# A change to a kernel

A Trainium2 kernel in Tile. Each change is traced through the code before it is run; then its result is given, and at the end why.

## The inputs

From the reference program:

~~~python
D_MODEL = 1024
BATCH = 1
SEQ = 512
DEPTH = 2
DEC_BATCH = 8
DEC_SEQ = 8
PAST_LEN = 4096
PAGE_SIZE = 128
N_MIXERS = 2
N_HGRN = (DEPTH + 1) // 2
N_S5 = DEPTH // 2
HG_HEAD_DIM = 128
HG_HEADS = D_MODEL // HG_HEAD_DIM
HG_QK_SCALE = HG_HEAD_DIM ** -0.5
CHUNK = 16
S5_GROUP = 16
S5_GROUPS = D_MODEL // S5_GROUP
S5_STATE = 64
D_FF = -(-8 * D_MODEL // (3 * 256)) * 256
PLE_DIM = 256
ALPHA = (2 * DEPTH) ** 0.25
BETA = (8 * DEPTH) ** -0.25
LN_EPS = 1e-5
RMS_EPS = 1e-6
kernel_name = 'hgrn2_s5_hybrid_decoder_step'
~~~

The reference program's inputs, by name, type and shape:

~~~text
x_prompt: float32 [1, 512, 1024]
x_sample: float32 [8, 8, 1024]
state_hgrn: float32 [1, 8, 8, 128, 128]
state_s5_re: float32 [1, 8, 64, 64]
state_s5_im: float32 [1, 8, 64, 64]
p_prompt: float32 [2, 1, 512, 256]
p_sample: float32 [2, 8, 8, 256]
hg_w_in: float32 [1, 1024, 4096]
hg_lower_bounds: float32 [1, 1024]
hg_gnorm_w: float32 [1, 128]
hg_w_out: float32 [1, 1024, 1024]
s5_a_re: float32 [1, 64, 64]
s5_a_im: float32 [1, 64, 64]
s5_b_re: float32 [1, 64, 64, 16]
s5_b_im: float32 [1, 64, 64, 16]
s5_c_re: float32 [1, 64, 16, 64]
s5_c_im: float32 [1, 64, 16, 64]
s5_d: float32 [1, 1024]
s5_log_step: float32 [1, 64]
s5_w_glu: float32 [1, 1024, 2048]
ln_mix_w: float32 [2, 1024]
ln_mix_b: float32 [2, 1024]
ffn_w_gate_up: float32 [2, 1024, 5632]
ffn_w_down: float32 [2, 2816, 1024]
ln_ffn_w: float32 [2, 1024]
ln_ffn_b: float32 [2, 1024]
ple_w_proj: float32 [2, 256, 1024]
ple_w_gate: float32 [2, 1024, 1024]
ple_norm_w: float32 [2, 1024]
~~~

## The kernel

This version passes the check below. Parts that the changes do not touch are left out, as marked.

~~~python
import math
from contextlib import ExitStack, contextmanager
import concourse.bass as bass
import concourse.tile as tile
from concourse import mybir
from concourse._compat import with_exitstack
FP32 = mybir.dt.float32
FP32R = mybir.dt.float32r
BF16 = mybir.dt.bfloat16
U32 = mybir.dt.uint32
ACT = mybir.ActivationFunctionType
OP = mybir.AluOpType
D = 1024
KD = D // 128
T = 576
NB = 288
NP = 512
H = 8
DFF = 2816
NF = DFF // 128
CHUNKS = [list(range(0, 8)), list(range(8, 16)), list(range(16, 22))]
ALPHA = 4.0 ** 0.25
QK = 128 ** -0.5
LN_EPS = 1e-5
RMS_EPS = 1e-6
NG = 64
BLOCKS = [[(0, 224), (512, 576)], [(224, 512)]]
KA = 28
R_W = 5
R_RAW = 2
LOAD_MM = 12
SPLIT_MM = 5
LOAD_S5 = 30
SPLIT_S5 = 14
SCAN_STEPS = 14
OCT = 7
ZFIRST = 4
LNEXP = "natural_log_exp_and_others"
# ... lines 39 to 74 left out
def ple_proj_order(i):
    return [("ple_w_proj", i, k, m * 128) for m in range(KD) for k in range(2)]
def ffn_order():
    out = []
    for c, fs in enumerate(CHUNKS):
        for j, f in enumerate(fs):
            out.append(("up", c, f))
            if j == 0 and c:
                out.append(("down", c - 1, None))
    out.append(("down", len(CHUNKS) - 1, None))
    return out
N_SLOTS = len(weight_order()) // 8
@with_exitstack
def hybrid_decoder_kernel(ctx: ExitStack, tc: tile.TileContext, a: dict):
    nc = tc.nc
    ctx.enter_context(tc.manual_schedule())
    const = ctx.enter_context(tc.tile_pool(name="const", bufs=1))
    xp = ctx.enter_context(tc.tile_pool(name="xp", bufs=1))
    wp = ctx.enter_context(tc.tile_pool(name="wp", bufs=1))
    psum = ctx.enter_context(tc.tile_pool(name="psum", bufs=1, space=bass.MemoryType.PSUM))
    def bank(tag, bufs):
        return psum.tile([128, 512], FP32, tag=tag, name=tag, bufs=bufs)
    def mm_bank():
        return bank("mm", 4)
    def tr_bank():
        return bank("tr", 2)
    cst = const.tile([128, 352], FP32, name="cst")
# ... lines 102 to 106 left out
    vec = const.tile([128, 11, KD], FP32, name="vec")
    nc.sync.dma_start(vec, a["vec"])
    eps = const.tile([128, 4], FP32, name="eps")
# ... lines 110 to 113 left out
    EPS_LN, EPS_RMS, ONE, ZERO = (eps[:, i:i + 1] for i in range(4))
    ones = {}
    for n in (128, 512, 1024):
        ones[n] = const.tile([128, 128], FP32, name=f"ones{n}")
        nc.vector.memset(ones[n], 1.0 / n)
    sgn = const.tile([128, 2], FP32, name="sgn")
# ... lines 120 to 123 left out
    SGN, NSG = sgn[:, 0:1], sgn[:, 1:2]
    xf_t = xp.tile([128, KD * T], FP32, name="xf")
    xf = xf_t.rearrange("p (b k c) -> p b k c", b=2, k=KD)
    xfh = xf_t.rearrange("p (k c) -> p k c", k=KD)
    XH, XL = {}, {}
    def block_tiles(kind, dtype, tiles, blk):
        tiles[blk] = XS[0].tile([128, KD, NB], dtype, tag=f"{kind}{blk}", name=f"{kind}{blk}")
        return tiles[blk]
    XS = []
    def act(out, in_, func, bias=None, scale=1.0):
        nc.scalar.activation(out, in_, func, bias=ZERO if bias is None else bias, scale=scale)
    def copy(out, in_):
        nc.scalar.activation(out, in_, ACT.Copy)
    def tt(out, x, y, op, eng=None):
        (eng or nc.vector).tensor_tensor(out, x, y, op=op)
    def stt(out, x, s, y, op0, op1):
        nc.vector.scalar_tensor_tensor(out, x, s, y, op0=op0, op1=op1)
    def f32(ap):
        return ap.bitcast(FP32)
    raw_t, hi_t, lo_t, owner = {}, {}, {}, {}
# ... lines 144 to 147 left out
    def w_dma():
        i = st["dma"]
        if i >= N_SLOTS:
            return
        st["dma"] += 1
        raw_t[i] = wp.tile([128, 1024], FP32, tag="wraw", name="wraw", bufs=R_RAW)
        st["queue"].dma_start(raw_t[i], a["w"][i])
        loaded[i] = st["t"]
    def w_conv(force=False):
# ... lines 157 to 167 left out
        pool, _, bufs, _ = rings[n]
# ... lines 169 to 172 left out
        hi_t[i] = pool.tile([128, 1024], FP32R, tag="whi" + n, name="whi", bufs=bufs)
        lo_t[i] = pool.tile([128, 1024], FP32R, tag="wlo" + n, name="wlo", bufs=bufs)
# ... lines 175 to 179 left out
    def passed(n):
        st["t"] += n
        w_conv()
    @contextmanager
    def more_weights(bufs, limit):
        with tc.tile_pool(name="wx", bufs=bufs) as pool:
            rings["ext"] = [pool, bufs, bufs, limit]
            yield
            assert pos["freed"] >= limit
            del rings["ext"]
    pos = {"i": 0, "freed": 0}
    def take(n):
        p = pos["i"]
        pos["i"] += n
        return p
    def w_ap(p, width=128):
        s, o = divmod(p, 8)
        while s not in hi_t:
            w_conv(True)
        return hi_t[s][:, o * 128:o * 128 + width], lo_t[s][:, o * 128:o * 128 + width]
    def free_to(p):
        while (pos["freed"] + 1) * 8 <= p:
            n = owner.pop(pos["freed"])
            pos["freed"] += 1
            rings[n][1] += 1
    def mm3(out, whi, wlo, rhi, rlo, start, stop):
        nc.tensor.matmul(out, whi, rhi, start=start, stop=False)
        nc.tensor.matmul(out, whi, rlo, start=False, stop=False)
        nc.tensor.matmul(out, wlo, rhi, start=False, stop=stop)
        passed(1)
    def unit(out, p, ks, rh, rl, blk, first=True, last=True):
        n = len(ks)
        for j, k in enumerate(ks):
            hi, lo = w_ap(p + j)
            mm3(out, hi, lo, rh(k, blk), rl(k, blk), first and j == 0, last and j == n - 1)
            yield
    later, tails, slow = [], {}, []
    def after(n, blk, fn):
        later.append([n, blk, fn])
    def tick():
        for it in list(later):
            it[0] -= 1
            if it[0] <= 0:
                later.remove(it)
                it[2]()
        for b in list(tails):
            step(tails[b])
    def settle(blk):
        for it in list(later):
            if it[1] == blk:
                later.remove(it)
                it[2]()
        if blk in tails:
            run(tails.pop(blk))
    def go(g):
        for n, _ in enumerate(g):
            if n % 2:
                tick()
    def run(g):
        for _ in g:
            pass
    def step(g, n=1):
        for _ in range(n):
            if next(g, StopIteration) is StopIteration:
                return False
        return True
    def cols(blk):
        return slice(blk * NB, blk * NB + NB)
    def x_hi(k, blk):
        return XH[blk][:, k, :]
    def x_lo(k, blk):
        return XL[blk][:, k, :]
    class LayerNorm:
        def __init__(self, pool, blk, w, b, permute):
            self.pool, self.blk, self.w, self.b, self.permute = pool, blk, w, b, permute
            self.cs = None
        def t(self, tag, bufs=2):
            return self.pool.tile([128, NB], FP32, tag=tag, name=tag, bufs=bufs)
        def y(self, m):
            return xf[:, self.blk, m, :]
# ... lines 260 to 273 left out
        def start(self):
            tails[self.blk] = self.tail()
            step(tails[self.blk])
# ... lines 277 to 327 left out
        def rest(self, m):
            hi = XH[self.blk][:, m, :]
            tt(XL[self.blk][:, m, :], self.y(m), f32(hi), OP.subtract, nc.gpsimd if m % 2 else None)
    def hgrn():
        es = ExitStack()
        hp = es.enter_context(tc.tile_pool(name="hp", bufs=1))
# ... lines 334 to 336 left out
        for l in (16, 32, 64, 128):
            segm[l] = hp.tile([128, T], BF16, name=f"seg{l}")
# ... lines 339 to 342 left out
        for i in range(2):
            t1 = hp.tile([128, 4, 128], FP32, name=f"att{i}")
            nc.gpsimd.memset(t1, 0.0)
            att_sb.append(t1)
            t2 = hp.tile([128, 64], FP32, name=f"ats{i}")
            nc.gpsimd.memset(t2, 0.0)
            ats_sb.append(t2)
        lbt = hp.tile([128, 5, KD], FP32, name="lbt")
# ... lines 351 to 357 left out
        def t576(tag, bufs=1):
            return hp.tile([128, T], FP32, tag=tag, name=tag, bufs=bufs)
        V = {}
        hd = {}
        def two_units(p, ks=range(KD)):
            pss = []
            for blk in range(2):
                ps = mm_bank()
                pss.append(ps)
                yield from unit(ps[:, :NB], p, list(ks), lambda k, b: xhih[:, k, cols(b)],
                                lambda k, b: xloh[:, k, cols(b)], blk)
            free_to(p + 8)
            hd["ps"] = pss
        def proj(h):
            if h % 2 == 0:
                p = take(16)
                V[h // 2] = hp.tile([128, 5, 256], FP32, tag="V", name="V", bufs=2)
# ... lines 375 to 390 left out
            L = t576("L")
# ... lines 392 to 402 left out
            qg = hp.tile([128, 2, T], FP32, tag="qg", name="qg", bufs=2)
# ... lines 404 to 412 left out
            KL = hp.tile([128, 768], FP32, tag="KL", name="KL")
# ... lines 414 to 425 left out
            QH, KH = t576("QH"), t576("KH")
            QL = hp.tile([128, 768], FP32, tag="QL", name="QL")
# ... lines 428 to 455 left out
            S0 = hp.tile([128, 8, 128], FP32, tag="S0", name="S0", bufs=2)
            nc.sync.dma_start(S0, a["s0"][h])
            d.update(KH=KH, QH=QH, KL=KL, QL=QL, K2=K2, Q2=Q2, E2=E2, gs=gs, S0=S0)
            yield
        def scan(h):
# ... lines 461 to 463 left out
            kT = hp.tile([128, 5, 128], FP32, tag="kT", name="kT")
# ... lines 465 to 492 left out
            S = hp.tile([128, 4, 128], FP32, tag="S", name="S")
            copy(S[:, 0, :], ps[:, 0:128])
            for j in range(1, 4):
                stt(S[:, j, :], S[:, j - 1, :], E2[:, j * 128 + 127:j * 128 + 128], ps[:, j * 128:j * 128 + 128],
                    OP.mult, OP.add)
            nc.sync.dma_start(a["hgp"][h], S[:, 3, :])
            vm = hp.tile([128, 8, 128], FP32, tag="vm", name="vm")
            nc.gpsimd.tensor_tensor(vm[64:128], Vh[64:128, 4:5, :].to_broadcast([64, 8, 128]),
# ... lines 501 to 519 left out
            So = hp.tile([128, 8, 128], FP32, tag="So", name="So")
            for half in range(2):
# ... lines 522 to 527 left out
                yield
            nc.sync.dma_start(a["hgs"][h], So)
            r = t576("r")
            for blk in range(2):
                ps = tr_bank()
                nc.tensor.matmul(ps[:, :NB], ones[128], sq[:, blk * NB:blk * NB + NB], start=True, stop=True)
                c = slice(blk * NB, blk * NB + NB)
                act(r[:, c], ps[:, :NB], ACT.Ln, bias=EPS_RMS)
            act(r, r, ACT.Exp, scale=-0.5)
# ... lines 537 to 544 left out
        for h in range(H):
            total = 88 if h % 2 == 0 else 48
            n = done = 0
            for _ in proj(h):
                n += 1
                while g is not None and done < (n - 8) * SCAN_STEPS / (total - 10):
                    step(g)
                    done += 1
            if g is not None:
                run(g)
            g = scan(h)
        xq.close()
        XS.append(ctx.enter_context(tc.tile_pool(name="xs", bufs=1, side="right")))
        for b in range(2):
# ... lines 559 to 563 left out
    def split_head(m):
        for b in range(2):
            n = 0
            for t0, t1 in BLOCKS[b]:
                o, c = xfh[:, m, t0:t1], slice(n, n + t1 - t0)
                n += t1 - t0
                copy(XH[b][:, m, c], o)
                tt(XL[b][:, m, c], o, f32(XH[b][:, m, c]), OP.subtract)
    def residual(m, blk, ps):
        y = xf[:, blk, m, :]
        stt(y, y, ALPHA, ps, OP.mult, OP.add)
    norm_pool = []
    def open_norm(w, b, permute):
        cm = tc.tile_pool(name="lnp", bufs=2, side="right")
        norm_pool.append(cm)
        pool = cm.__enter__()
        return [LayerNorm(pool, blk, w, b, permute) for blk in range(2)]
    def close_norm():
        norm_pool.pop().__exit__(None, None, None)
    def mix_out():
        es, g = hgrn()
        p0 = take(64)
        held = []
        for m in range(4):
            ps = mm_bank()
            held.append(ps)
            for _ in unit(ps[:, :NB], p0 + m * 8, list(range(7)), x_hi, x_lo, 0, last=False):
                step(g)
        run(g)
        es.close()
        ln = open_norm(1, 2, False)
        split_head(7)
        for blk in range(2):
            n = 0
            for t0, t1 in BLOCKS[blk]:
                for m in range(0, KD, 4):
                    nc.sync.dma_start(xf[:, blk, m:m + 4, n:n + t1 - t0], a["xt"][:, m:m + 4, t0:t1])
                n += t1 - t0
        with more_weights(4, (p0 + 64) // 8):
            for blk in range(2):
                for m in range(KD):
                    if blk == 0 and m < 4:
                        ps = held[m]
                        run(unit(ps[:, :NB], p0 + m * 8 + 7, [7], x_hi, x_lo, 0, first=False))
                    else:
                        ps = mm_bank()
                        go(unit(ps[:, :NB], p0 + m * 8, list(range(KD)), x_hi, x_lo, blk))
# ... lines 611 to 614 left out
    def ffn(i, first, background=None, before_norm=None):
        es = ExitStack()
        fp = es.enter_context(tc.tile_pool(name="fp", bufs=2))
        es2 = ExitStack()
        bg = iter(())
        hhi, hlo = {}, {}
        def h_hi(f, blk):
            return hhi[f][:, cols(blk)]
        def h_lo(f, blk):
            return hlo[f][:, cols(blk)]
        def act_units(f, blk, psg, psu):
            c = cols(blk)
            if blk == 0:
                hhi[f] = fp.tile([128, T], FP32R, tag="hhi", name="hhi", bufs=10)
                hlo[f] = fp.tile([128, T], FP32R, tag="hlo", name="hlo", bufs=10)
            s = fp.tile([128, NB], FP32, tag="fs", name="fs", bufs=2)
            act(s, psg[:, :NB], ACT.Silu)
            tt(s, s, psu[:, :NB], OP.mult)
            copy(hhi[f][:, c], s)
            tt(hlo[f][:, c], s, f32(hhi[f][:, c]), OP.subtract)
        order = ffn_order()
        n = 0
        while n < len(order):
            kind, c, f = order[n]
            if kind == "up":
                fs = [f]
                p = pos["i"]
                if n == 0:
                    fs = CHUNKS[0][:first]
                    n += first - 1
                    es2.enter_context(more_weights(2 * first - R_W, p // 8 + 2 * first))
                take(16 * len(fs))
                for blk in range(2):
# ... lines 648 to 651 left out
                    for j, ff in enumerate(fs):
# ... lines 653 to 657 left out
                        if blk == 1:
                            free_to(p + 16 * j + 16)
                        step(bg, 2)
                if len(fs) > 1:
                    es2.close()
                    if background:
                        bg = background(es2)
            else:
                ks = CHUNKS[c]
                nk = len(ks)
                p = take(nk * KD)
                if c < len(CHUNKS) - 1:
                    for m in range(KD):
                        for blk in range(2):
                            ps = mm_bank()
                            go(unit(ps[:, :NB], p + m * nk, ks, h_hi, h_lo, blk))
                            y = xf[:, blk, m, :]
                            if c == 0:
                                residual(m, blk, ps[:, :NB])
                            else:
                                tt(y, y, ps[:, :NB], OP.add)
                            step(bg, 2)
                        free_to(p + m * nk + nk)
                else:
                    split = before_norm() if before_norm else None
                    ln = open_norm(5 + 2 * i, 6 + 2 * i, i == 0)
                    for blk in range(2):
                        for m in range(KD):
                            ps = mm_bank()
                            go(unit(ps[:, :NB], p + m * nk, ks, h_hi, h_lo, blk))
                            if blk == 1:
                                free_to(p + m * nk + nk)
                            y = xf[:, blk, m, :]
                            tt(y, y, ps[:, :NB], OP.add)
                            ln[blk].added(m)
# ... lines 693 to 695 left out
            if n == len(order) - 3:
                run(bg)
                es2.close()
                es2.enter_context(more_weights(2, (pos["i"] + 16 * 2 + len(CHUNKS[-1]) * KD) // 8))
        es2.close()
        es.close()
    def embeddings(i, pool):
        raw, hi, lo = (pool.tile([128, 2, T], d, tag=n, name=n)
                       for n, d in (("praw", FP32), ("phi", FP32R), ("plo", FP32R)))
        nc.gpsimd.dma_start(raw, a["p"][i])
        def split():
            for k in range(2):
                copy(hi[:, k], raw[:, k])
                tt(lo[:, k], raw[:, k], f32(hi[:, k]), OP.subtract)
        return (hi, lo), split
    def ple_proj(pj, pin):
        hi, lo = pin
        p = take(16)
        for m in range(KD):
            for blk in range(2):
                ps = mm_bank()
                run(unit(ps[:, :NB], p + 2 * m, [0, 1], lambda k, b: hi[:, k, cols(b)],
                         lambda k, b: lo[:, k, cols(b)], blk))
                copy(pj[:, m, cols(blk)], ps[:, :NB])
                yield
            free_to(p + 2 * m + 2)
    def ple_gate(i, pj, pp, order, emit, second=None):
        p = take(64)
        qs = [None, None]
        def gated(m, blk, ps):
            s = pp.tile([128, NB], FP32, tag="ps", name="ps", bufs=2)
            act(s, ps[:, :NB], ACT.Sigmoid)
            e = pj[:, m, cols(blk)]
            tt(e, e, s, OP.mult)
            if m == 0:
                qs[blk] = pp.tile([128, NB], FP32, tag="pq", name="pq", bufs=2)
                act(qs[blk], e, ACT.Square)
            else:
                sq = pp.tile([128, NB], FP32, tag="psq", name="psq", bufs=1)
                act(sq, e, ACT.Square)
                tt(qs[blk], qs[blk], sq, OP.add)
        def finish(blk, light=False):
            ps = tr_bank()
            nc.tensor.matmul(ps[:, :NB], ones[1024], qs[blk], start=True, stop=True)
            r = pp.tile([128, NB], FP32, tag="pr", name="pr", bufs=1)
# ... lines 741 to 745 left out
            for m in range(KD):
                e = pj[:, m, cols(blk)]
                if light:
                    act(e, e, ACT.Identity, scale=vec[:, 9 + i, m:m + 1])
                    tt(e, e, r, OP.mult, nc.gpsimd)
                else:
                    stt(e, e, vec[:, 9 + i, m:m + 1], r, OP.mult, OP.mult)
                tt(xf[:, blk, m, :], xf[:, blk, m, :], e, OP.add, nc.gpsimd if light or m % 2 else None)
                emit(m, blk)
                if light or m % 4 == 3:
                    yield
        def start(blk, light=False):
            tails[blk] = finish(blk, light)
            step(tails[blk])
        for blk, m in order:
            if m == 0:
# ... lines 762 to 772 left out
                after(3, 2, lambda: start(0))
        return start
    zw_d = nc.dram_tensor("zw_scratch", (128, NG, 128), FP32).ap()
    mg_d = nc.dram_tensor("mg_scratch", (128, NG, 128), FP32).ap()
    cl_d = nc.dram_tensor("cl_scratch", (128, NG, 128), FP32).ap()
    wt_d = nc.dram_tensor("wt_scratch", (8 * NG, 128), FP32).ap()
    u_d = nc.dram_tensor("u_scratch", (2, NG, 16, 8, 36), FP32).ap()
    y_d = nc.dram_tensor("y_scratch", (2, NG, 16, 8, 36), FP32).ap()
    lam8 = const.tile([128, 2, NG], FP32, name="lam8")
    ZL = const.tile([128, NG, 10], FP32, name="zl")
    def s5_prep(es):
        sp = es.enter_context(tc.tile_pool(name="sp", bufs=1))
        return s5_prep_steps(sp)
    def s5_prep_steps(sp):
        def s64(name):
            return sp.tile([128, NG], FP32, name=name)
        par = sp.tile([128, 3, NG], FP32, name="par")
        nc.gpsimd.dma_start(par, a["s5p"])
        are, aim = par[:, 0], par[:, 1]
        V = nc.vector
# ... lines 793 to 799 left out
        MAGIC = 12582912.0
# ... lines 801 to 814 left out
        lr = sp.tile([128, 9, NG], FP32, name="lr")
        li = sp.tile([128, 9, NG], FP32, name="li")
# ... lines 817 to 851 left out
        for half, (x, y) in enumerate(((cr, ci), (ci, cr))):
            hs = slice(64 * half, 64 * half + 64)
            V.tensor_copy(cA[hs], x[hs])
            V.tensor_copy(cB[hs], y[hs])
# ... lines 856 to 858 left out
        wri = sp.tile([128, 8, NG], FP32, tag="big", name="wri", bufs=2)
# ... lines 860 to 868 left out
        wts = sp.tile([128, 4, 128], FP32, tag="big", name="wts", bufs=2)
# ... lines 870 to 872 left out
        zt = sp.tile([16, 112], FP32, name="zt")
        V.memset(zt, 0.0)
        for s in range(1, 8):
            nc.gpsimd.dma_start(mg_d[16 * s:16 * s + 16, :, 0:16 * s],
                                zt[:, None, 0:16 * s].to_broadcast([16, NG, 16 * s]))
        yield
        sd = sp.tile([128, 16], FP32, name="sd")
        nc.gpsimd.dma_start(sd, a["s5d"])
        bst = []
        for j in range(3):
            t = sp.tile([128, 5, 16], FP32, name=f"bst{j}")
            V.memset(t, 0.0)
            bst.append(t)
        kt = {}
        ld, cls = {}, {}
        def load(b):
            bc = sp.tile([128, 4, 4, 16], FP32, tag="bc", name="bc", bufs=2)
            nc.sync.dma_start(bc, a["s5bc"][:, b])
            wr = sp.tile([128, 4, 2, 64], FP32, tag="wr", name="wr", bufs=2)
            nc.sync.dma_start(wr, bass.AP(tensor=wt_d.tensor, offset=wt_d.offset + 4 * b * 128,
                                          ap=[[NG * 128, 8], [0, 16], [1, 512]]))
            bt = sp.tile([128, 4, 2, 64], FP32, tag="bT", name="bT", bufs=2)
            sbt = a["s5bt"]
            nc.sync.dma_start(bt, bass.AP(tensor=sbt.tensor, offset=sbt.offset + b * 512,
                                          ap=[[0, 8], [NG * 128, 16], [1, 512]]))
            ld[b] = bc, wr, bt
        def coeffs(b):
            bc, wr, bt = ld[b]
            g = slice(4 * b, 4 * b + 4)
            t = sp.tile([128, 4, 16], FP32, tag="bt", name="bt")
            bs = bst[b % 3]
# ... lines 904 to 906 left out
            cl = sp.tile([128, 4, 9, 16], FP32, tag="cl", name="cl", bufs=3)
            ct = sp.tile([128, 4, 9, 16], FP32, tag="big", name="ct", bufs=2)
            sh = [128, 4, 9, 16]
            for dst, x, y in ((cl, bc[:, 2], lr), (ct, bc[:, 3], li)):
                tt(dst, x[:, :, None, :].to_broadcast(sh),
                   y[:, :, g].rearrange("p t g -> p g t")[:, :, :, None].to_broadcast(sh), OP.mult)
            tt(cl, cl, ct, OP.add)
            nc.gpsimd.dma_start(cl_d[:, g, :].rearrange("p g (t c) -> p g t c", t=8), cl[:, :, 1:9, :])
            cls[b] = cl
        def inputs(b):
            bc, wr, bt = ld.pop(b)
            g = slice(4 * b, 4 * b + 4)
            zw = sp.tile([128, 4, 2, 64], FP32, tag="zw", name="zw", bufs=1)
            z2 = sp.tile([128, 4, 2, 64], FP32, tag="big", name="z2", bufs=2)
            tt(zw, wr[:, :, 0:1, :].to_broadcast([128, 4, 2, 64]), bt, OP.mult)
            tt(z2[:, :, 0], wr[:, :, 1], bt[:, :, 1], OP.mult)
            tt(z2[:, :, 1], wr[:, :, 1], bt[:, :, 0], OP.mult)
            tt(zw[:, :, 0], zw[:, :, 0], z2[:, :, 0], OP.subtract)
            stt(zw[:, :, 1], zw[:, :, 1], -1.0, z2[:, :, 1], OP.mult, OP.subtract)
            nc.gpsimd.dma_start(zw_d[:, g, :], zw.rearrange("p g r k -> p g (r k)"))
        def lag_kernels(b):
            cl = cls.pop(b)
            half, bb = divmod(b, 8)
            if bb == 0:
                kt[half] = sp.tile([128, 8, 128], FP32, name="kt", tag="kt", bufs=2)
            ps = tr_bank()
            bf = bst[b % 3].rearrange("p g c -> p (g c)")
            for j in range(4):
                nc.tensor.matmul(ps[32 * j:32 * j + 32, 0:128], bf[:, 16 * j:16 * j + 32],
                                 cl[:, j, 0:8, :].rearrange("p t c -> p (t c)"), start=True, stop=True)
            copy(kt[half][:, bb, :], ps[:, 0:128])
            stt(kt[half][:, bb, 0:16], idpat, sd[:, b:b + 1], kt[half][:, bb, 0:16], OP.mult, OP.add)
        def toeplitz(half, s, j):
            dst = mg_d[16 * s:16 * s + 16].rearrange("c (b j) k -> c b j k", j=4)
            nc.gpsimd.dma_start(dst[:, half * 8:half * 8 + 8, j, 16 * s:128],
                                kt[half][32 * j:32 * j + 16, :, 0:128 - 16 * s])
# ... lines 943 to 962 left out
            if len(todo) % 4 == 0:
                yield
    U, HS = {}, {}
    def chunk_tiles(kind, tiles, blk):
        t = block_tiles(kind, FP32, {}, blk)
        tiles[blk] = t.rearrange("p k c -> p (k c)").rearrange("p (g k) -> p g k", k=36)
    def s5_emit(m, blk):
        nc.sync.dma_start(u_d[blk, 8 * m:8 * m + 8].rearrange("g c s k -> (g c) (s k)"), xf[:, blk, m, :])
        if m == 5:
            chunk_tiles("xh", U, blk)
        if m in (5, 7):
            g = slice(0, 32) if m == 5 else slice(32, 64)
            for s in range(8):
                nc.sync.dma_start(U[blk][16 * s:16 * s + 16, g], u_d[blk, g, :, s, :].rearrange("g c k -> c g k"))
    def products(w, o, x):
        ps = mm_bank()
        xo = x[:, 8 * o:8 * o + 8, :].rearrange("p g k -> p (g k)")
        for j in range(8):
            c = slice(36 * j, min(36 * j + 64, NB))
            for r in (0, 64):
                nc.tensor.matmul(ps[r:r + 64, c], w[:, j, r:r + 64], xo[:, c], start=True, stop=True)
                passed(0.2)
        return ps[:, :NB].rearrange("p (g k) -> p g k", k=36)
    def octet(pool, src, o, tag, bufs, eng=None):
        t = pool.tile([128, 8, 128], FP32, tag=tag, name=tag, bufs=bufs)
        (eng or nc.sync).dma_start(t, src[:, 8 * o:8 * o + 8, :])
        return t
    def z_part(blk, o, zw):
        v = products(zw, o, U[blk])
        g = slice(8 * o, 8 * o + 8)
        if blk == 0:
            copy(HS[0][:, g, 1:KA], v[:, :, 0:KA - 1])
            copy(ZL[:, g, 0:9], v[:, :, KA - 1:36])
        else:
            copy(HS[1][:, g, 1:36], v[:, :, 0:35])
            copy(ZL[:, g, 9:10], v[:, :, 35:36])
    def lag_part(blk, o, mg):
        v = products(mg, o, U[blk])
        copy(U[blk][:, 8 * o:8 * o + 8, :], v)
    def out_part(blk, o, cl, y_tile):
        v = products(cl, o, HS[blk])
        y = U[blk][:, 8 * o:8 * o + 8, :]
        tt(y, y, v, OP.add)
        if o % 4 == 0:
            stage["y"] = y_tile()
        act(stage["y"][:, 8 * (o % 4):8 * (o % 4) + 8, :], y, ACT.Gelu_apprx_tanh)
        if o % 4 == 3:
            g = slice(8 * (o - 3), 8 * (o + 1))
            for t in range(8):
                nc.sync.dma_start(y_d[blk, g, :, t, :].rearrange("g c k -> c g k"),
                                    stage["y"][16 * t:16 * t + 16])
    stage = {}
    def y_load(blk, m, pool):
        yt = pool.tile([128, NB], FP32, tag="yt", name="yt", bufs=3)
        nc.sync.dma_start(yt, y_d[blk, 8 * m:8 * m + 8].rearrange("g c s k -> (g c) (s k)"))
        yield
        if m == 0:
            block_tiles("xh", FP32R, XH, blk)
            block_tiles("xl", FP32R, XL, blk)
        copy(XH[blk][:, m, :], yt)
        tt(XL[blk][:, m, :], yt, f32(XH[blk][:, m, :]), OP.subtract, nc.gpsimd if m % 2 else None)
    def chunk_state(j):
        return HS[0][:, :, j] if j < KA else HS[1][:, :, j - KA]
    def advance(out, hj, z, n=None, work=None):
        def b(t):
            return t if n is None else t[:, :, None].to_broadcast([128, NG, n])
        sh = [128, NG] if n is None else [128, NG, n]
        m, c = work or [const.tile(sh, FP32, tag=t, name=t, bufs=2) for t in ("am", "ac")]
        lrb, lib = b(lam8[:, 0]), b(lam8[:, 1])
        tt(m, hj, lrb, OP.mult)
        tt(c[0:64], hj[64:128], lib[64:128], OP.mult)
        tt(c[64:128], hj[0:64], lib[0:64], OP.mult)
        tt(m, m, z, OP.add)
        tt(out, m, c, OP.add)
    def chunk_scan(j0, j1):
        for j in range(j0, j1):
            advance(chunk_state(j + 1), chunk_state(j), ZL[:, :, 0] if j + 1 == KA else chunk_state(j + 1))
            yield
    def layer0_to_1():
        right = ExitStack()
        pins = []
        def before_norm():
            pool = right.enter_context(tc.tile_pool(name="p0", bufs=1, side="right"))
            pin, split = embeddings(0, pool)
            pins.append(pin)
            return split
        ffn(0, 4, s5_prep, before_norm)
        left = ExitStack()
        pp = left.enter_context(tc.tile_pool(name="pp0", bufs=1))
        pj = pp.tile([128, KD, T], FP32, name="pj")
        for _ in ple_proj(pj, pins[0]):
            tick()
        s5 = {}
        def second():
            right.close()
            st.update(queue=nc.gpsimd, load=LOAD_S5, limit=(pos["i"] + 16) // 8)
            zp = right.enter_context(tc.tile_pool(name="zp", bufs=1, side="right"))
            s5["zw"] = [octet(zp, zw_d, o, "zw", 8, nc.gpsimd) for o in range(8)]
            s5["zp"] = zp
            s5["pin"], split = embeddings(1, zp)
            after(24, 1, split)
        with more_weights(3, (pos["i"] + 64) // 8):
            start = ple_gate(0, pj, pp, [(b, m) for b in range(2) for m in range(KD)], s5_emit, second)
        st.update(lo=nc.gpsimd, split=SPLIT_S5)
        def octets(pool, bufs, uses, aside=()):
            ring = []
            def load():
                n = len(ring)
                if n < len(uses):
                    src, o = uses[n]
                    ring.append(octet(pool, src, o, "oct", bufs, nc.gpsimd if n in aside else None))
            for _ in range(bufs):
                load()
            for n, (_, o) in enumerate(uses):
                yield o, ring[n]
                load()
        def eights(src):
            return [(src, o) for o in range(8)]
        op = right.enter_context(tc.tile_pool(name="op", bufs=1, side="right"))
        ring = octets(op, OCT, eights(mg_d) + eights(cl_d), [OCT])
        first = next(ring)
        settle(0)
        for b in range(2):
            chunk_tiles("xl", HS, b)
        nc.vector.memset(HS[0][:, :, 0:1], 0.0)
        for o in range(8):
            z_part(0, o, s5["zw"][o])
            if o == 1:
                start(1, True)
            elif o > 1:
                step(tails[1], 2)
        settle(1)
        run(chunk_scan(1, KA))
        lag_part(0, *first)
        for _ in range(OCT - 1):
            lag_part(0, *next(ring))
        st.update(limit=N_SLOTS)
        left.close()
        pj1 = left.enter_context(tc.tile_pool(name="pp1", bufs=1)).tile([128, KD, T], FP32, name="pj1")
        work = ExitStack()
        wk = work.enter_context(tc.tile_pool(name="wk", bufs=1))
        ytags = ["praw", "phi"]
        def y_tile():
            t = s5["zp"].tile([128, 32, 36], FP32, tag=ytags[0], name="yo")
            ytags.reverse()
            return t
        def samples(tag, n=1):
            t = s5["zp"].tile([128, n, NG, 8], FP32, tag=tag, name="sm")
            return [t[:, i] for i in range(n)]
        h0, = samples("praw")
        nc.gpsimd.dma_start(h0, a["h0"])
        nc.vector.tensor_scalar(HS[0][:, :, KA:36], h0, NSG, None, op0=OP.mult)
        proj = ple_proj(pj1, s5["pin"])
        step(proj, 10)
        for _ in range(8 - OCT):
            lag_part(0, *next(ring))
        run(proj)
        for o in range(ZFIRST):
            z_part(1, o, s5["zw"][o])
        y_loads = [[y_load(b, m, wk) for m in range(KD)] for b in range(2)]
        for o in range(8):
            out_part(0, *next(ring), y_tile)
            if o == 6:
                for m in range(3):
                    step(y_loads[0][m])
        run(ring)
        so, tmp = samples("plo", 2)
        advance(so, HS[0][:, :, KA:36], ZL[:, :, 1:9], 8, (so, tmp))
        nc.vector.tensor_scalar(so, so, NSG, None, op0=OP.mult)
        nc.gpsimd.dma_start(a["s5s"], so)
        scan = chunk_scan(KA, 63)
        def y_in(b, m):
            run(y_loads[b][m])
            if m < 5:
                step(y_loads[b][m + 3])
        for o in range(ZFIRST, 8):
            z_part(1, o, s5["zw"][o])
            y_in(0, o - ZFIRST)
        right.close()
        late = work.enter_context(tc.tile_pool(name="late", bufs=1))
        ring = octets(late, 4, eights(mg_d) + eights(cl_d))
        first = next(ring)
        def y_tile():
            return late.tile([128, 32, 36], FP32, tag="yo", name="yo", bufs=2)
        for m in range(8 - ZFIRST, KD):
            y_in(0, m)
            step(scan)
        po = wk.tile([128, NG], FP32, name="po")
        def last_states():
            yield from scan
            advance(po, chunk_state(63), ZL[:, :, 9])
            nc.vector.tensor_scalar(po, po, NSG, None, op0=OP.mult)
            nc.gpsimd.dma_start(a["s5o"], po)
            yield
        tails["scan"] = last_states()
        ln = open_norm(3, 4, False)
        gp = work.enter_context(tc.tile_pool(name="gp", bufs=1))
        p0 = take(128)
        with more_weights(3, (p0 + 128) // 8):
            for blk, m in [(b, m) for h in (0, 4) for b in range(2) for m in range(h, h + 4)]:
                p = p0 + 16 * m
                if (blk, m) == (0, 3):
                    settle("scan")
                    st.update(queue=nc.sync, lo=nc.vector, load=LOAD_MM, split=SPLIT_MM)
                    for _ in range(8):
                        out_part(1, *next(ring), y_tile)
                    run(ring)
                    for y in y_loads[1][:3]:
                        step(y)
                pss = []
                for n in range(2):
                    pss.append(mm_bank())
                    g = unit(pss[n][:, :NB], p + 8 * n, list(range(KD)), x_hi, x_lo, blk)
                    if (blk, m) == (0, 0):
                        for k, _ in enumerate(g):
                            if k % 2:
                                lag_part(1, *(first or next(ring)))
                                first = None
                                tick()
                                tick()
                    else:
                        go(g)
                psv, psg = pss
                if blk == 1:
                    free_to(p + 16)
                if (blk, m) == (0, 3):
                    for n in range(KD):
                        y_in(1, n)
                s = gp.tile([128, NB], FP32, tag="gs", name="gs", bufs=3)
                act(s, psg[:, :NB], ACT.Sigmoid)
                tt(s, s, psv[:, :NB], OP.mult)
                residual(m, blk, s)
                ln[blk].added(m)
        work.close()
        return left, pj1
    def y_emit(m, blk):
        nc.sync.dma_start(a["y"][:, m, blk * NB:blk * NB + NB], xf[:, blk, m, :])
    xq = ExitStack()
    xqp = xq.enter_context(tc.tile_pool(name="xq", bufs=1, side="right"))
    xhih = xqp.tile([128, KD, T], FP32R, name="xhi")
    xloh = xqp.tile([128, KD, T], FP32R, name="xlo")
    for k in range(KD):
        nc.sync.dma_start(xfh[:, k, :], a["xt"][:, k, :])
        if k == 3:
            for _ in range(R_RAW):
# ... lines 1208 to 1219 left out
    pp = left.enter_context(tc.tile_pool(name="pp2", bufs=1))
# ... lines 1221 to 1224 left out
    settle(1)
    left.close()
_OUTS = [
    ("y", (128, KD, T)),
    ("hgp", (H, 128, 128)),
    ("hgs", (H, 128, 8, 128)),
    ("s5o", (128, NG)),
    ("s5s", (128, NG, 8)),
]
def _order():
    return [t for b in BLOCKS for t0, t1 in b for t in range(t0, t1)]
def _layout(i):
    import numpy as np
    def arr(n):
        return np.asarray(i[n])
    c = np.ascontiguousarray
    z = {}
    order = weight_order()
    w = np.empty((N_SLOTS, 128, 8, 128), np.float32)
    src = {n: arr(n) for n in ("hg_w_in", "hg_w_out", "s5_w_glu", "ffn_w_gate_up", "ffn_w_down", "ple_w_proj",
                               "ple_w_gate")}
    for j, (n, l, k, col) in enumerate(order):
        w[j // 8, :, j % 8, :] = src[n][l, k * 128:k * 128 + 128, col:col + 128]
    z["w"] = w.reshape(N_SLOTS, 128, 1024)
    def tokens(p, s):
        return np.concatenate([p.reshape(NP, -1), s.reshape(64, -1)], 0)
    def feat(x):
        return x.T.reshape(-1, 128, T).transpose(1, 0, 2)
    def perm(x):
        sh = x.shape[:-1]
        return x[..., _order()].reshape(*sh, 2, 36, 8).swapaxes(-1, -2).reshape(*sh, T)
    z["xt"] = c(feat(tokens(arr("x_prompt"), arr("x_sample"))))
    pp, ps = arr("p_prompt"), arr("p_sample")
    z["p"] = c(np.stack([perm(feat(tokens(pp[l], ps[l]))) for l in range(2)]))
    def cols(v):
        return v.reshape(KD, 128).T
    vs = [arr("hg_lower_bounds")[0]]
    for n in ("ln_mix", "ln_ffn"):
        for l in range(2):
            vs += [arr(n + "_w")[l], arr(n + "_b")[l]]
    vs += [arr("ple_norm_w")[0], arr("ple_norm_w")[1]]
    z["vec"] = c(np.stack([cols(v) for v in vs], 1))
    cst = np.zeros((128, 352), np.float32)
    cst[:, 0:128] = np.eye(128)
    q = np.arange(128)
    for b in range(8):
        cst[64 + 8 * b:72 + 8 * b, 128 + b] = 1.0
    for p in range(128):
        if p % 32 < 16:
            cst[p, 136 + p % 32] = 1.0
    cst[:, 152] = arr("hg_gnorm_w")[0]
    cst[:, 160:288] = q[:, None] <= q[None, :]
    s, t = np.arange(64)[:, None], np.arange(64)[None, :]
    cst[64:, 288:352] = (s // 8 == t // 8) & (s <= t)
    z["cst"] = cst
    z["s0"] = c(arr("state_hgrn")[0].transpose(1, 2, 0, 3))
    def rip(re, im):
        return np.concatenate([re, im], 0)
    are, aim = arr("s5_a_re")[0].T, arr("s5_a_im")[0].T
    ls = np.broadcast_to(arr("s5_log_step")[0][None, :], (64, NG))
    z["s5p"] = c(np.stack([rip(x, x) for x in (are, aim, ls)], 1))
    br, bi = (arr(n)[0].transpose(1, 0, 2) for n in ("s5_b_re", "s5_b_im"))
    cr, ci = (arr(n)[0].transpose(2, 0, 1) for n in ("s5_c_re", "s5_c_im"))
    bc = np.stack([rip(br, bi), rip(bi, br), rip(cr, ci), rip(ci, cr)], 1)
    z["s5bc"] = c(bc.reshape(128, 4, 16, 4, 16).transpose(0, 2, 1, 3, 4))
    z["s5bt"] = c(np.stack([arr(n)[0].transpose(2, 0, 1) for n in ("s5_b_re", "s5_b_im")], 2))
    d = arr("s5_d")[0].reshape(16, 4, 16)
    sd = np.zeros((4, 32, 16), np.float32)
    sd[:, :16, :] = d.transpose(1, 2, 0)
    z["s5d"] = c(sd.reshape(128, 16))
    z["h0"] = c(rip(*(arr(n)[0].transpose(2, 1, 0) for n in ("state_s5_re", "state_s5_im"))))
    return z
def _unlayout(r):
    import numpy as np
    y = np.empty((T, D), np.float32)
    y[_order()] = np.asarray(r["y"]).reshape(128, KD, 2, 8, 36).transpose(2, 4, 3, 1, 0).reshape(T, D)
    c = np.ascontiguousarray
    hgs = np.asarray(r["hgs"]).transpose(2, 0, 1, 3)
    o, s = np.asarray(r["s5o"]), np.asarray(r["s5s"])
    return (c(y[:NP])[None], c(y[NP:]).reshape(8, 8, D), c(r["hgp"])[None, None],
            c(o[:64].T)[None, None], c(o[64:].T)[None, None],
            c(hgs)[None], c(s[:64].transpose(2, 1, 0))[None], c(s[64:].transpose(2, 1, 0))[None])
def kernel(**inputs):
    import numpy as np
    import concourse.bacc as bacc
    from concourse.bass_utils import run_bass_kernel_spmd
# ... lines 1311 to 1313 left out
    for n, v in ins.items():
        aps[n] = nc.dram_tensor(f"in_{n}_dram", v.shape, mybir.dt.from_np(v.dtype), kind="ExternalInput").ap()
        arrays[f"in_{n}_dram"] = v
    for n, shape in _OUTS:
        aps[n] = nc.dram_tensor(f"out_{n}_dram", shape, FP32, kind="ExternalOutput").ap()
# ... lines 1319 to 1323 left out
~~~

## The check

Each version is built for the chip and then run in the instruction-level simulator with its race detector on. The run must end, and the outputs must be finite and agree with the reference within bounds. A version can fail by a data race, a semaphore race, a deadlock, NaN or inf, wrong values, a read of memory that it has not written, or a refusal by the build. The simulator fills memory that was never written with NaN and refuses most reads of bytes that still belong to an earlier tile. Tile gives a tile its slot at its first write; tiles of one tag take their slots in the order in which the code first writes them, while other ready work may be reordered; a deadlock over slots is found when the kernel is built.

## Change 1, to the kernel above

~~~diff
--- before.py
+++ after.py
@@ -776,8 +776,8 @@
     mg_d = nc.dram_tensor("mg_scratch", (128, NG, 128), FP32).ap()
     cl_d = nc.dram_tensor("cl_scratch", (128, NG, 128), FP32).ap()
     wt_d = nc.dram_tensor("wt_scratch", (8 * NG, 128), FP32).ap()
-    u_d = nc.dram_tensor("u_scratch", (2, NG, 16, 8, 36), FP32).ap()
-    y_d = nc.dram_tensor("y_scratch", (2, NG, 16, 8, 36), FP32).ap()
+    u_d = nc.dram_tensor("u_scratch", (2, KD, 8, 16, 8, 36), FP32).ap()
+    y_d = nc.dram_tensor("y_scratch", (2, KD, 8, 16, 8, 36), FP32).ap()
     lam8 = const.tile([128, 2, NG], FP32, name="lam8")
     ZL = const.tile([128, NG, 10], FP32, name="zl")
     def s5_prep(es):
@@ -966,14 +966,18 @@
     def chunk_tiles(kind, tiles, blk):
         t = block_tiles(kind, FP32, {}, blk)
         tiles[blk] = t.rearrange("p k c -> p (k c)").rearrange("p (g k) -> p g k", k=36)
+    def feature_rows(scratch):
+        return scratch.rearrange("s c g k -> (c g) s k")
+    def step_rows(scratch):
+        return scratch.rearrange("s c g k -> (s c) (g k)")
     def s5_emit(m, blk):
-        nc.sync.dma_start(u_d[blk, 8 * m:8 * m + 8].rearrange("g c s k -> (g c) (s k)"), xf[:, blk, m, :])
-        if m == 5:
+        nc.sync.dma_start(feature_rows(u_d[blk, m]), xf[:, blk, m, :].rearrange("p (s k) -> p s k", k=36))
+        if m == 2:
             chunk_tiles("xh", U, blk)
-        if m in (5, 7):
-            g = slice(0, 32) if m == 5 else slice(32, 64)
-            for s in range(8):
-                nc.sync.dma_start(U[blk][16 * s:16 * s + 16, g], u_d[blk, g, :, s, :].rearrange("g c k -> c g k"))
+        for n in range(KD) if m == KD - 1 else ():
+            u_load(n, blk)
+    def u_load(m, blk):
+        nc.sync.dma_start(U[blk][:, 8 * m:8 * m + 8, :].rearrange("p g k -> p (g k)"), step_rows(u_d[blk, m]))
     def products(w, o, x):
         ps = mm_bank()
         xo = x[:, 8 * o:8 * o + 8, :].rearrange("p g k -> p (g k)")
@@ -999,28 +1003,22 @@
     def lag_part(blk, o, mg):
         v = products(mg, o, U[blk])
         copy(U[blk][:, 8 * o:8 * o + 8, :], v)
-    def out_part(blk, o, cl, y_tile):
+    def out_part(blk, o, cl, pool):
         v = products(cl, o, HS[blk])
         y = U[blk][:, 8 * o:8 * o + 8, :]
         tt(y, y, v, OP.add)
-        if o % 4 == 0:
-            stage["y"] = y_tile()
-        act(stage["y"][:, 8 * (o % 4):8 * (o % 4) + 8, :], y, ACT.Gelu_apprx_tanh)
-        if o % 4 == 3:
-            g = slice(8 * (o - 3), 8 * (o + 1))
-            for t in range(8):
-                nc.sync.dma_start(y_d[blk, g, :, t, :].rearrange("g c k -> c g k"),
-                                    stage["y"][16 * t:16 * t + 16])
-    stage = {}
-    def y_load(blk, m, pool):
-        yt = pool.tile([128, NB], FP32, tag="yt", name="yt", bufs=3)
-        nc.sync.dma_start(yt, y_d[blk, 8 * m:8 * m + 8].rearrange("g c s k -> (g c) (s k)"))
+        t = pool.tile([128, 8, 36], FP32, tag="yo", name="yo", bufs=3)
+        act(t, y, ACT.Gelu_apprx_tanh)
+        nc.sync.dma_start(step_rows(y_d[blk, o]), t.rearrange("p g k -> p (g k)"))
+    def y_load(blk, m, yt):
+        nc.sync.dma_start(yt.rearrange("p (s k) -> p s k", k=36), feature_rows(y_d[blk, m]))
         yield
         if m == 0:
             block_tiles("xh", FP32R, XH, blk)
             block_tiles("xl", FP32R, XL, blk)
         copy(XH[blk][:, m, :], yt)
         tt(XL[blk][:, m, :], yt, f32(XH[blk][:, m, :]), OP.subtract, nc.gpsimd if m % 2 else None)
+        yield
     def chunk_state(j):
         return HS[0][:, :, j] if j < KA else HS[1][:, :, j - KA]
     def advance(out, hj, z, n=None, work=None):
@@ -1078,7 +1076,8 @@
                 load()
         def eights(src):
             return [(src, o) for o in range(8)]
-        op = right.enter_context(tc.tile_pool(name="op", bufs=1, side="right"))
+        op_pool = ExitStack()
+        op = op_pool.enter_context(tc.tile_pool(name="op", bufs=1, side="right"))
         ring = octets(op, OCT, eights(mg_d) + eights(cl_d), [OCT])
         first = next(ring)
         settle(0)
@@ -1101,11 +1100,6 @@
         pj1 = left.enter_context(tc.tile_pool(name="pp1", bufs=1)).tile([128, KD, T], FP32, name="pj1")
         work = ExitStack()
         wk = work.enter_context(tc.tile_pool(name="wk", bufs=1))
-        ytags = ["praw", "phi"]
-        def y_tile():
-            t = s5["zp"].tile([128, 32, 36], FP32, tag=ytags[0], name="yo")
-            ytags.reverse()
-            return t
         def samples(tag, n=1):
             t = s5["zp"].tile([128, n, NG, 8], FP32, tag=tag, name="sm")
             return [t[:, i] for i in range(n)]
@@ -1119,34 +1113,37 @@
         run(proj)
         for o in range(ZFIRST):
             z_part(1, o, s5["zw"][o])
-        y_loads = [[y_load(b, m, wk) for m in range(KD)] for b in range(2)]
+        y_loads = {}
+        def y_start(b, o):
+            if o > 1:
+                if (o - 2) % 4 == 0:
+                    yts.append(y_pool.tile([128, 4, NB], FP32, tag=y_tags[(o - 2) // 4], name="yt"))
+                y_loads[b, o - 2] = y_load(b, o - 2, yts[-1][:, (o - 2) % 4, :])
+                step(y_loads[b, o - 2])
+        yts, y_pool, y_tags = [], s5["zp"], ("phi", "praw")
         for o in range(8):
-            out_part(0, *next(ring), y_tile)
-            if o == 6:
-                for m in range(3):
-                    step(y_loads[0][m])
+            out_part(0, *next(ring), wk)
+            y_start(0, o)
         run(ring)
         so, tmp = samples("plo", 2)
         advance(so, HS[0][:, :, KA:36], ZL[:, :, 1:9], 8, (so, tmp))
         nc.vector.tensor_scalar(so, so, NSG, None, op0=OP.mult)
         nc.gpsimd.dma_start(a["s5s"], so)
         scan = chunk_scan(KA, 63)
-        def y_in(b, m):
-            run(y_loads[b][m])
-            if m < 5:
-                step(y_loads[b][m + 3])
         for o in range(ZFIRST, 8):
             z_part(1, o, s5["zw"][o])
-            y_in(0, o - ZFIRST)
-        right.close()
+            if o - ZFIRST < 2:
+                y_start(0, 8 + o - ZFIRST)
+            step(y_loads[0, o - ZFIRST])
+        op_pool.close()
         late = work.enter_context(tc.tile_pool(name="late", bufs=1))
         ring = octets(late, 4, eights(mg_d) + eights(cl_d))
         first = next(ring)
-        def y_tile():
-            return late.tile([128, 32, 36], FP32, tag="yo", name="yo", bufs=2)
         for m in range(8 - ZFIRST, KD):
-            y_in(0, m)
+            step(y_loads[0, m])
             step(scan)
+        right.close()
+        y_pool, y_tags = late, ("yt0", "yt1")
         po = wk.tile([128, NG], FP32, name="po")
         def last_states():
             yield from scan
@@ -1164,11 +1161,12 @@
                 if (blk, m) == (0, 3):
                     settle("scan")
                     st.update(queue=nc.sync, lo=nc.vector, load=LOAD_MM, split=SPLIT_MM)
-                    for _ in range(8):
-                        out_part(1, *next(ring), y_tile)
+                    for n in range(8):
+                        out_part(1, *next(ring), wk)
+                        y_start(1, n)
                     run(ring)
-                    for y in y_loads[1][:3]:
-                        step(y)
+                    y_start(1, 8)
+                    y_start(1, 9)
                 pss = []
                 for n in range(2):
                     pss.append(mm_bank())
@@ -1187,7 +1185,7 @@
                     free_to(p + 16)
                 if (blk, m) == (0, 3):
                     for n in range(KD):
-                        y_in(1, n)
+                        step(y_loads[1, n])
                 s = gp.tile([128, NB], FP32, tag="gs", name="gs", bufs=3)
                 act(s, psg[:, :NB], ACT.Sigmoid)
                 tt(s, s, psv[:, :NB], OP.mult)
@@ -1233,6 +1231,8 @@
 ]
 def _order():
     return [t for b in BLOCKS for t0, t1 in b for t in range(t0, t1)]
+def _features():
+    return [128 * m + 16 * g + c for m in range(KD) for c in range(16) for g in range(8)]
 def _layout(i):
     import numpy as np
     def arr(n):
@@ -1243,6 +1243,12 @@
     w = np.empty((N_SLOTS, 128, 8, 128), np.float32)
     src = {n: arr(n) for n in ("hg_w_in", "hg_w_out", "s5_w_glu", "ffn_w_gate_up", "ffn_w_down", "ple_w_proj",
                                "ple_w_gate")}
+    ft = _features()
+    for n in ("hg_w_in", "s5_w_glu", "ffn_w_gate_up", "ple_w_gate"):
+        src[n] = src[n][:, ft, :]
+    for n in ("hg_w_out", "ffn_w_down", "ple_w_proj", "ple_w_gate"):
+        src[n] = src[n][:, :, ft]
+    src["s5_w_glu"] = src["s5_w_glu"][:, :, ft + [D + f for f in ft]]
     for j, (n, l, k, col) in enumerate(order):
         w[j // 8, :, j % 8, :] = src[n][l, k * 128:k * 128 + 128, col:col + 128]
     z["w"] = w.reshape(N_SLOTS, 128, 1024)
@@ -1253,7 +1259,7 @@
     def perm(x):
         sh = x.shape[:-1]
         return x[..., _order()].reshape(*sh, 2, 36, 8).swapaxes(-1, -2).reshape(*sh, T)
-    z["xt"] = c(feat(tokens(arr("x_prompt"), arr("x_sample"))))
+    z["xt"] = c(feat(tokens(arr("x_prompt"), arr("x_sample"))[:, ft]))
     pp, ps = arr("p_prompt"), arr("p_sample")
     z["p"] = c(np.stack([perm(feat(tokens(pp[l], ps[l]))) for l in range(2)]))
     def cols(v):
@@ -1261,8 +1267,8 @@
     vs = [arr("hg_lower_bounds")[0]]
     for n in ("ln_mix", "ln_ffn"):
         for l in range(2):
-            vs += [arr(n + "_w")[l], arr(n + "_b")[l]]
-    vs += [arr("ple_norm_w")[0], arr("ple_norm_w")[1]]
+            vs += [arr(n + "_w")[l][ft], arr(n + "_b")[l][ft]]
+    vs += [arr("ple_norm_w")[0][ft], arr("ple_norm_w")[1][ft]]
     z["vec"] = c(np.stack([cols(v) for v in vs], 1))
     cst = np.zeros((128, 352), np.float32)
     cst[:, 0:128] = np.eye(128)
@@ -1297,7 +1303,8 @@
 def _unlayout(r):
     import numpy as np
     y = np.empty((T, D), np.float32)
-    y[_order()] = np.asarray(r["y"]).reshape(128, KD, 2, 8, 36).transpose(2, 4, 3, 1, 0).reshape(T, D)
+    rows = np.asarray(r["y"]).reshape(128, KD, 2, 8, 36).transpose(2, 4, 3, 1, 0).reshape(T, D)
+    y[np.ix_(_order(), _features())] = rows
     c = np.ascontiguousarray
     hgs = np.asarray(r["hgs"]).transpose(2, 0, 1, 3)
     o, s = np.asarray(r["s5o"]), np.asarray(r["s5s"])
~~~

### Trace

1. The diff, hunk by hunk.
 - `u_d` and `y_d` become (2, KD, 8, 16, 8, 36), indexed block, octet, step, channel, group, chunk.
 - `feature_rows` and `step_rows` are new views. `s5_emit` writes `u_d[blk, m]`, calls `chunk_tiles` at m 2 and issues eight `u_load` calls at m 7.
 - `out_part` takes a pool and writes a [128, 8, 36] `yo` tile (3 slots). `y_load` takes a ready slice and has a second `yield`.
 - Pool `op` moves to its own stack `op_pool`. `y_tile` and `y_in` go, and `y_start` comes.
 - `late` opens while `zp` is still open. `right.close()` moves below the m = 4..7 loop.
 - Block 1 calls `y_start(1, n)`, then `step(y_loads[1, n])`.
 - Host: `_features()` permutes weights, `xt`, `vec` and the returned `y`.

2. Scratch views. One `u_d[blk, m]` is 8·16·8·36 = 36864 floats with strides s 4608, c 288, g 36, k 1. `(c g)` merges because 8·36 = 288, giving 128 rows of stride 36. `(s c)` merges because 16·288 = 4608, and `(g k)` is 288 contiguous floats. Both sides of the emit DMA are [128, 8, 36], and both sides of `u_load` are [128, 288]. SBUF partitions come from dim 0 alone, as the Trainium skill's SBUF page requires. The views are legal.

3. Does U keep its meaning? Row p = 8c+g of xf goes to [s, c, g, k], and `step_rows` puts that on U partition 16s+c, group 8m+g. The old code put channel c of step s on partition 16s+c. They agree if xf row 8c+g of tile m holds feature 128m+16g+c. `_features()` gives, at index 128m+8c+g, exactly 128m+16g+c. For m=0, row 9 (c=1, g=1) it is 17, which is channel 1 of group 1. The last, row 127 of m=7, is 896+112+15 = 1023. Correct.

4. The return path. `out_part` leaves partition 16t+c, group g, chunk k. `step_rows(y_d[blk, o])` stores [t, c, g, k], and `feature_rows` reads it back to row 8c+g, columns (t k). That is the xf order again, so XH and XL for the GLU agree with permuted rows of `s5_w_glu`.

5. Host weights, matrix by matrix. Matrices that read the model width need permuted rows: `hg_w_in`, `s5_w_glu`, `ffn_w_gate_up`, `ple_w_gate`, all listed. Matrices that write it need permuted columns: `hg_w_out`, `ffn_w_down`, `ple_w_proj`, `ple_w_gate`, all listed. The GLU has 2048 columns and `ft + [D + f for f in ft]` permutes each half. `hg_w_out` rows and `hg_w_in` columns stay in head order, and so do `lbt`'s source vs[0], the s0 state and cst[:, 152]. The inner FFN width and the 256-wide p rows stay. LN and PLE norm vectors take `[ft]`. The ones-matmul in `finish` sums all rows, so order does not matter there. `weight_order` and the LayerNorm body are left out; neither is changed.

6. Is `xt` consistent on its second load? `mix_out` reloads xf from `a["xt"]`, permuted, and adds the permuted `hg_w_out` product. On output, `rows` has column 128m+p and `np.ix_(_order(), _features())` scatters it to the true feature. Token indices are as before.

7. The tile of U. `chunk_tiles("xh", U, blk)` at m 2 reuses tag `xh{blk}` with one slot. Its first write is `u_load(0, blk)` at m 7. Could a gate matmul on the old XH[blk] come later? `finish(blk)` reads `qs[blk]`, which sums all eight m of that block, so those matmuls precede it. All eight loads are issued before `z_part` reads: block 0 by `settle(0)`, block 1 by `settle(1)`. Closed.

8. DRAM ordering. The Trainium skill's DMA page says two DMAs on one queue are not ordered for a read after a write. Here the read of `u_d[blk, n]` and the write of `u_d[blk, m]` are both traced accesses of one DRAM tensor, covering the same 36864 elements when n = m, and the framework puts the completion wait there. The same holds for `y_d`, written by octet o and read by `y_load` o two octets later.

9. `y_start` by hand, block 0. o = 0, 1 do nothing. At o=2, (0)%4 = 0, a tile with tag "phi" is made and y_load 0 goes to slice 0. o = 3, 4, 5 fill slices 1..3. At o=6 a tile with tag "praw" is made, and m 4 goes to slice 0; o=7 gives m 5. In the z loop o=4 calls `y_start(0, 8)` (m 6) and o=5 calls `y_start(0, 9)` (m 7). The second steps take m 0..3 in that loop and 4..7 in the next. Every generator is created before its second step. The added `yield` makes `step` return True after copy and subtract are issued; nothing is skipped.

10. Are "phi" and "praw" free? `run(proj)` has issued all reads of phi, and the PLE split has read the old praw. The `h0` sample in praw is read by `tensor_scalar` into HS[0] before the loop. `plo` is used by so and tmp only. Each tile is 4·288·4 = 4608 bytes, as [128, 2, 576] is. The slot waits point to earlier code.

11. XH[0] and XL[0] take the slots of U[0] and HS[0]. Their creation at m 0's second step, o = ZFIRST, follows all `out_part(0, ...)` calls and `advance(so, HS[0]...)`. `scan` starts with `chunk_state(28)`, which is HS[1][:, :, 0], so it needs no HS[0]. In block 1, `settle("scan")` and eight `out_part(1)` calls precede the first `step(y_loads[1, 0])`. Closed.

12. Space when `late` opens beside zp: four octets 16384 plus yt0 and yt1 9216 give 25600 bytes. `op` held 7·4096 = 28672 in that gap beside the same zp, so late fits where op did. `wk` swaps yt 3·1152 for yo 3·1152. After `right.close()` the old late was 16384+2·4608 = 25600, so lnp, gp and wx face the same total. On the right side op closes before zp, last in first out.

13. Can the sync queue block on itself? A late octet load waits for block 0's `out_part` matmuls, which read op octets loaded earlier. A yo slot waits for its y write three octets back. A y load waits for a y write two octets back, whose Gelu precedes it. In block 1, yt0 and yt1 are each made once. `y_start` reads `y_pool` and `y_tags` from the enclosing function, so it sees `late` then. Every wait points backward, so no cycle forms.

14. `out_part` on its engines: the Gelu runs on ScalarE from U in SBUF to the SBUF tile, [128, 8, 36] on both sides, and the DMA reads all 288 columns just written. The calls of `passed` keep their count, so the weight ring moves as before.

15. Weighing: no fault followed from a step. The riskiest new access is the y load into zp's "phi" and "praw" tiles, of which "praw" stays live while `late` is open. It is closed by `right.close()` standing after the last `step(y_loads[0, m])`, and by `op_pool.close()` freeing 28672 bytes for 25600. The second risk, the feature permutation, closes matrix by matrix. The forecast is a pass.

Verdict before the run: it passes the check (chance of passing: 90 in 100).

### Result

The version passed the check.

## Why change 1 passed

A near version deadlocked:

~~~text
DeadlockException: Deadlock detected!
Tile xh0_10797 (needed by I-10799, InstActivation from kernel.py::136) is waiting for a slot of tag 'xh0' (without tag= or offset=, a tile's tag is its name) of pool 'xs' (bufs=1); all of that tag's slots are held by xh0_9610.
Tile mm_10909 (needed by I-10910, InstMatmult from kernel.py::987) is waiting for a slot of tag 'mm' (without tag= or offset=, a tile's tag is its name) of pool 'psum' (bufs=4); all of that tag's slots are held by mm_10803, mm_10828, mm_10853, mm_10886.
If the tiles on a line above must be live at the same time, raise bufs= for their tag or give some of them another tag.
  line 1318, in kernel: with tile.TileContext(nc) as tc:
~~~

From that version to this one (the hunks that bear on the fault; 2 others are left out):

~~~diff
--- before.py
+++ after.py
@@ -1114,13 +1114,15 @@
         for o in range(ZFIRST):
             z_part(1, o, s5["zw"][o])
-        y_loads = [[y_load(b, m, wk) for m in range(KD)] for b in range(2)]
-        def y_step(b, o):
-            if 0 <= o - 4 < KD:
-                step(y_loads[b][o - 4])
-            if 0 <= o - 2 < KD:
-                step(y_loads[b][o - 2])
+        y_loads = {}
+        def y_start(b, o):
+            if o > 1:
+                if (o - 2) % 4 == 0:
+                    yts.append(y_pool.tile([128, 4, NB], FP32, tag=y_tags[(o - 2) // 4], name="yt"))
+                y_loads[b, o - 2] = y_load(b, o - 2, yts[-1][:, (o - 2) % 4, :])
+                step(y_loads[b, o - 2])
+        yts, y_pool, y_tags = [], s5["zp"], ("phi", "praw")
         for o in range(8):
             out_part(0, *next(ring), wk)
-            y_step(0, o)
+            y_start(0, o)
         run(ring)
         so, tmp = samples("plo", 2)
@@ -1131,12 +1133,16 @@
         for o in range(ZFIRST, 8):
             z_part(1, o, s5["zw"][o])
-            y_step(0, 8 + o - ZFIRST)
-        right.close()
+            if o - ZFIRST < 2:
+                y_start(0, 8 + o - ZFIRST)
+            step(y_loads[0, o - ZFIRST])
+        op_pool.close()
         late = work.enter_context(tc.tile_pool(name="late", bufs=1))
         ring = octets(late, 4, eights(mg_d) + eights(cl_d))
         first = next(ring)
-        for n in range(16 - ZFIRST, KD + 4):
-            y_step(0, n)
+        for m in range(8 - ZFIRST, KD):
+            step(y_loads[0, m])
             step(scan)
+        right.close()
+        y_pool, y_tags = late, ("yt0", "yt1")
         po = wk.tile([128, NG], FP32, name="po")
         def last_states():
@@ -1158,6 +1164,8 @@
                     for n in range(8):
                         out_part(1, *next(ring), wk)
-                        y_step(1, n)
+                        y_start(1, n)
                     run(ring)
+                    y_start(1, 8)
+                    y_start(1, 9)
                 pss = []
                 for n in range(2):
@@ -1177,6 +1185,6 @@
                     free_to(p + 16)
                 if (blk, m) == (0, 3):
-                    for n in range(8, KD + 4):
-                        y_step(1, n)
+                    for n in range(KD):
+                        step(y_loads[1, n])
                 s = gp.tile([128, NB], FP32, tag="gs", name="gs", bufs=3)
                 act(s, psg[:, :NB], ACT.Sigmoid)
~~~

The easiest place to break was the reuse of U[0]'s slot by XH[0]. Both are tag `xh0` in pool `xs` with one slot, and `y_load` makes XH[0] in its second step at m 0.

The near version's `y_step(b, o)` ran that second step at o - 4. At o = 4, inside the `out_part(0, ...)` loop, `copy(XH[blk][:, m, :], yt)` needed the slot while octets 5 to 7 still had to read and add into U[0]. The message says so: `xh0_10797`, needed by I-10799, an InstActivation, waits for the slot held by `xh0_9610`, which is likely U[0]. The m 0 subtract on VectorE needs XH, so later adds `tt(y, y, v, OP.add)` likely queue behind it. Then the `mm` banks are not read and I-10910, the next `products` matmul, gets none.

This version only starts the DMA in `y_start`. The second step is `step(y_loads[0, o - ZFIRST])`, after all eight `out_part(0, ...)` calls and after `advance(so, HS[0][:, :, KA:36], ...)`, the last use of HS[0]. For block 1 it is `step(y_loads[1, n])`, after the eight `out_part(1, ...)` calls. That XH[0] had to wait for the holder of the tag's only slot is in the message; that the slot is freed by its holder's last access is inferred, and the pass is consistent with it.

The loads stay ahead in separate `phi`, `praw`, `yt0` and `yt1` tiles.

The trace in hindsight. The forecast was right. Step 11 decided it, though step 15 ranked the zp tiles as the riskiest access instead.

Step 10 is false in "`plo` is used by so and tmp only": `embeddings` also makes a tile of tag `plo`, read as `lo` in `ple_proj`; `run(proj)` precedes `samples("plo", 2)`, so the closure holds.

Step 11 is false in "eight `out_part(1)` calls precede the first `step(y_loads[1, 0])`": `y_start(1, 2)` steps that generator after three of them. The later, second step is what creates XH[1].

Step 8 rested on the framework tracking DRAM accesses; the pass is consistent with that. The pass also settles the space and permutation doubts in the simulator. The chip: not run.

To carry over. When a pipelined load's second stage makes a tile in a one-slot tag that an earlier tile still holds, check that this stage is issued after the last read and write of the old tile, separately from when its DMA starts.
